# A change to a kernel

A Trainium2 kernel in Tile. Each change is traced through the code before it is run; then its result is given, and at the end why.

## The inputs

From the reference program:

~~~python
D_MODEL = 1024
BATCH = 1
SEQ = 256
DEPTH = 2
GRID_W = 64
CTX_LEN = 256
Q_BLOCK = 128
ROPE_THETA = 10000.0
NORM_EPS = 1e-6
N_MOD = 6
GQA_HEADS = 8
GQA_KV_HEADS = 2
GQA_GROUP = GQA_HEADS // GQA_KV_HEADS
GQA_HEAD_DIM = 64
GQA_WIDTH = GQA_HEADS * GQA_HEAD_DIM
LRU_WIDTH = 512
LRU_BLOCKS = 8
LRU_BLOCK_W = LRU_WIDTH // LRU_BLOCKS
CONV_WIDTH = 4
CONV_PAD = (1, 2)
LRU_C = 8.0
MLA_HEADS = 8
MLA_NOPE = 64
MLA_ROPE = 32
MLA_V = 64
MLA_Q_LORA = 384
MLA_KV_LORA = 256
MLA_WIDTH = MLA_HEADS * MLA_V
N_BRANCHES = 3
IN_WIDTHS = (GQA_WIDTH, GQA_KV_HEADS * GQA_HEAD_DIM, GQA_KV_HEADS * GQA_HEAD_DIM, LRU_WIDTH, LRU_WIDTH,
             MLA_Q_LORA, MLA_KV_LORA, MLA_ROPE, N_BRANCHES * D_MODEL)
IN_WIDTH = sum(IN_WIDTHS)
N_EXPERTS = 16
N_GROUPS = 4
EXPERTS_PER_GROUP = N_EXPERTS // N_GROUPS
TOPK_GROUPS = 1
GROUP_SCORE_TOPK = 2
TOP_K = 2
EXPERT_FF = 512
ROUTED_SCALE = 1.0
kernel_name = 'hybrid_gqa_rglru_mla_moe_prefix'
~~~

The reference program's inputs, by name, type and shape:

~~~text
x: float32 [1, 256, 1024]
c: float32 [1, 1024]
ctx: float32 [1, 256, 1024]
c_ctx: float32 [1024]
w_mod: float32 [2, 1024, 6144]
b_mod: float32 [2, 6144]
norm_mix: float32 [2, 1024]
norm_ffn: float32 [2, 1024]
w_in: float32 [2, 1024, 5536]
gqa_q_norm: float32 [2, 64]
gqa_k_norm: float32 [2, 64]
conv_w: float32 [2, 4, 512]
conv_b: float32 [2, 512]
lru_w_a: float32 [2, 2, 8, 64, 64]
lru_b_a: float32 [2, 2, 512]
lru_w_i: float32 [2, 2, 8, 64, 64]
lru_b_i: float32 [2, 2, 512]
lru_lam: float32 [2, 2, 512]
mla_q_a_norm: float32 [2, 384]
mla_w_qb: float32 [2, 384, 768]
mla_kv_a_norm: float32 [2, 256]
mla_w_kvb: float32 [2, 256, 1024]
w_branch_attn: float32 [2, 512, 1024]
w_branch_lru: float32 [2, 512, 1024]
w_branch_mla: float32 [2, 512, 1024]
w_out: float32 [2, 1024, 1024]
router_w: float32 [1024, 16]
router_bias: float32 [16]
moe_w_gate: float32 [2, 16, 1024, 512]
moe_w_up: float32 [2, 16, 1024, 512]
moe_w_down: float32 [2, 16, 512, 1024]
final_norm: float32 [1024]
~~~

## The kernel

This version passes the check below. Parts that the changes do not touch are left out, as marked.

~~~python
# ... lines 1 to 4 stand in the diff
import concourse.bass as bass
import concourse.tile as tile
from concourse import mybir
from concourse.bass import ds
F32 = mybir.dt.float32
F32R = mybir.dt.float32r
BF = mybir.dt.bfloat16
I32 = mybir.dt.int32
AF = mybir.ActivationFunctionType
OP = mybir.AluOpType
# ... lines 15 to 17 left out
D = 1024
KC = D // 128
NL = 2
EPS = 1e-6
NE = 16
# ... lines 23 to 25 left out
WG = 2048
SPLIT = 512
NS = 2
ND = NE - NS
# ... lines 30 to 32 left out
MADE = ((0,), (1,), (2,), (3,), (4,), (5, 6), (7, 8), (9, 10), (12, 13), (0, 11), (15,), (14,))
HALF = {p: (b, i) for b in range(5, 10) for i, p in enumerate(MADE[b])}
KEPT = (4, 8)
ROWS = {b: 128 * i for i, b in enumerate((0, 9, 1, 2, 3, 5, 6, 7, 10, 11))}
NROW = 128 * len(ROWS)
PROW = [ROWS.get(p, 0) if p < 5 else ROWS.get(HALF[p][0], 0) + 64 * HALF[p][1] for p in range(ND)]
PCAP = [0 if (p if p < 5 else HALF[p][0]) in KEPT else n for p, n in enumerate(DCAP)]
LISTED = (11, 10, 5, 1), (6, 2, 9, 0), (7, 3, 4, 8)
N0 = (5, 4)
NW = (4, 6, 6)
# ... lines 43 to 57 left out
class Net:
    def __init__(self, tc, ins, out, ctx):
        self.tc, self.nc, self.I, self.out, self.ctx = tc, tc.nc, ins, out, ctx
        e = ctx.enter_context
        self.const = e(tc.tile_pool(name="const", bufs=1))
        self.small = e(tc.tile_pool(name="small", bufs=4))
        self.wp = e(tc.tile_pool(name="wp", bufs=4))
        self.ps = e(tc.tile_pool(name="ps", bufs=1, space=PSUM))
# ... lines 66 to 72 stand in the diff
    def c(self, name):
        o, w = _OFF[name]
        return self.cp[:, o:o + w]
    def acc(self):
        return self.ps.tile([128, 512], F32, name="acc", bufs=4)
    def at(self):
        return self.ps.tile([128, 512], F32, name="at", bufs=2)
    def tp(self):
        return self.ps.tile([128, 512], F32, name="tp", bufs=2)
    def load(self, src, k):
# ... lines 83 to 85 left out
        w = self.wp.tile([128, WG], F32, name="w")
# ... lines 87 to 91 left out
    def copy(self, out, in_):
        self.flip ^= 1
        if self.flip:
            self.nc.scalar.copy(out, in_)
        else:
            self.nc.vector.tensor_copy(out, in_)
# ... lines 98 to 100 left out
    def fill(self):
        self.credit += self.rate
        while self.credit >= 1:
            self.credit -= 1
            next(self.units, None)
    def drain(self):
        for _ in self.units:
            pass
    @contextmanager
    def in_order(self, engine):
        bb = self.nc.cur_bb.bb
        n = len(bb.instructions)
        yield
        ins = [i for i in bb.instructions[n:] if i.engine == engine]
        for a, b in zip(ins, ins[1:]):
            self.tc.add_manual_dep(b, a.name, mybir.DependencyInfo(mybir.DependencyClass.NoSync,
                                                                   mybir.DependencyReason.DATA), reason="in_order")
    def mm3(self, acc, ah, al, bh, bl, start, stop):
        nc = self.nc
        nc.tensor.matmul(acc, ah, bh, start=start, stop=False)
        nc.tensor.matmul(acc, ah, bl, start=False, stop=False)
        nc.tensor.matmul(acc, al, bh, start=False, stop=stop)
    def rstd(self, ss, n, width, out=None):
        nc = self.nc
        v = self.small.tile([128, 8], F32, name="rv")
        r = self.small.tile([128, 8], F32, name="rr") if out is None else out
# ... lines 127 to 129 left out
    def split(self, src):
# ... lines 131 to 134 left out
        nc.scalar.copy(h, src)
        nc.vector.tensor_sub(l, src, h.bitcast(F32))
        return h, l
    def proj_pairs(self, parts, lh, ll, evac):
        n = parts[0][0].shape[2]
        kc = sum(h.shape[1] for h, _ in parts)
        for pair in ((2, 3), (0, 1)):
            accs = {t: self.acc() for t in pair}
            kk = 0
            for h, l in parts:
                for k in range(h.shape[1]):
                    for t in pair:
# ... lines 147 to 151 left out
            for t in pair:
# ... lines 153 to 158 left out
    def proj_tok(self, ws, lh, ll, tiles, evac, first=0, pre=()):
        accs = {t: self.acc() for t in tiles}
        n = ws[0].shape[2]
        kc = sum(w.shape[1] for w in ws)
# ... lines 163 to 165 left out
        for w in ws:
            for k0 in range(0, w.shape[1], step):
                h, l = pre.pop(0) if pre else self.split(w[:, k0:min(k0 + step, w.shape[1])])
                for k in range(h.shape[1]):
                    for t in tiles:
                        a = slice((t - first) * 128, (t - first + 1) * 128)
# ... lines 172 to 176 left out
    def proj_ch(self, w, hh, hl, t0, bank=None):
        nc = self.nc
        a = (bank or self.acc)()
# ... lines 180 to 189 left out
    def setup(self):
# ... lines 191 to 208 left out
        self.xd = self.dr.tile([512, D], F32, name="xd")
        self.h2d = self.dr.tile([512, D], F32, name="h2d")
        self.yd = self.dr.tile([NROW + 1, D], F32, name="yd")
        self.hp4, self.hn4, self.hba, self.hbi = (const.tile([128, 16], F32, name=n)
                                                  for n in ("hp4", "hn4", "hba", "hbi"))
        with self.pool("setup", side="right") as T:
# ... lines 215 to 221 left out
            nc.scalar.activation(x, z, AF.Exp, scale=-1.0)
# ... lines 223 to 237 left out
    def mod_steps(self, l, g):
# ... lines 239 to 241 left out
        ps = self.at() if (l, g) == (0, 1) else self.acc()
# ... lines 243 to 261 left out
        if g:
            X = self.const.tile([128, 2, 8], F32, name=f"mod{l}{g}")
# ... lines 264 to 283 left out
    def norm_r(self, x, junk):
        ss = self.small.tile([128, 1], F32, name="ss")
# ... lines 286 to 291 left out
    def first_in(self, hp, hh, hl):
        nc = self.nc
        xT = hp.tile([128, 8, 512], F32, name="xT")
# ... lines 295 to 304 left out
        def turn(t):
            x = xs[t]
            self.norm_x(x, x, hp.tile([128, D], F32, name="junk"))
            for k0 in (0, 4):
                tp = self.tp()
                for k in range(4):
                    nc.tensor.transpose(tp[:, k * 128:(k + 1) * 128], x[:, (k0 + k) * 128:(k0 + k + 1) * 128],
                                        self.ident)
                self.copy(xT[:, k0:k0 + 4, t * 128:(t + 1) * 128], tp.rearrange("p (k q) -> p k q", q=128))
# ... lines 314 to 336 left out
        def parts(n, w, k, m):
# ... lines 338 to 450 left out
    def gqa_in(self, l, G, T, hh, hl, tiles, pre):
# ... lines 452 to 460 left out
        gs = G.tile([128, 64], F32, name="gs")
# ... lines 462 to 516 left out
        if l:
            qs = []
            self.proj_tok(pre[0], hh, hl, tiles, lambda *a: qs.append(a), pre=pre[1])
            pairs = self.proj_pairs(self.split_kv(l), hh, hl, put_kv)
# ... lines 521 to 627 left out
    def mla_in(self, l, M, T, hh, hl, tiles):
# ... lines 629 to 650 left out
        def flip(src, n, nt, g, dh, dl):
# ... lines 652 to 666 left out
    def mla_half(self, l, half, T, tiles, om):
# ... lines 668 to 686 left out
        def flip(src, dst, tl):
# ... lines 688 to 715 left out
    def branch(self, l, b, o, T, th, m, mh=None, ml=None, ws=None):
# ... lines 717 to 741 left out
    def after_mix(self, l, XP, tiles, mh, ml, x, h2, ws, oh=None):
        nc = self.nc
        nt = len(tiles)
        rt = self.routing_tiles(XP, l, nt)
        rw = self.c("rw").rearrange("p (k e) -> p k e", e=NE)
        with self.pool("am", side="left" if l else "right") as T:
            G = {}
            xT = {1: T.tile([128, 8, 256], F32, name="xT")} if l else {}
            def rows(s):
# ... lines 751 to 762 left out
                full = [128, 8, NE]
# ... lines 764 to 771 left out
            ssq = {}
            def proj(s, n):
                cols = slice(n * 512, (n + 1) * 512)
                def put(t, a):
# ... lines 776 to 778 left out
                    if n == 0:
                        ssq[t] = self.small.tile([128, 2], F32, name="ssq")
                    nc.scalar.activation(y, x[t][:, cols], AF.Square, accum_out=ssq[t][:, n:n + 1])
                self.proj_tok(ws[n], mh, ml, (2 * s, 2 * s + 1), put, tiles[0])
            def flip(s, n):
                if s not in xT:
                    xT[s] = T.tile([128, 8, 256], F32, name="xT")
# ... lines 786 to 862 left out
    def routing_tiles(self, pool, l, nt):
# ... lines 864 to 868 left out
        if l == 0:
            r["idx"] = pool.tile([128, 12], I32, name="ridx")
            r["idx1"] = pool.tile([128, 1], I32, name="ridx1")
            r["tok"] = pool.tile([128, len(KEPT), 4], F32, name="rtok")
            r["ws"] = pool.tile([128, len(KEPT)], F32, name="rws")
# ... lines 874 to 879 left out
            r["slot"] = pool.tile([128, NE // 2], I32, name="rslot")
        return r
    def choose(self, T, rt, lg, i0):
# ... lines 883 to 888 left out
        nc.scalar.activation(th, lg, AF.Tanh, scale=0.5)
# ... lines 890 to 923 left out
        pr, w1, w2, tot = tl("pr", NE), tl("w1", 1), tl("w2", 1), tl("tot", 1)
        V.tensor_mul(pr, o1, sc)
        V.tensor_reduce(w1, pr, axis=AX.X, op=OP.add)
        V.tensor_mul(pr, o2, sc)
        V.tensor_reduce(w2, pr, axis=AX.X, op=OP.add)
        V.tensor_add(tot, w1, w2)
        V.reciprocal(tot, tot)
        V.tensor_mul(rt["w1"][:, t2], w1, tot)
        V.tensor_mul(rt["w2"][:, t2], w2, tot)
        if "idx" not in rt:
            V.tensor_mul(rt["we"], o1, rt["w1"].to_broadcast([128, 2, NE]))
            V.tensor_mul(pr, o2, rt["w2"].to_broadcast([128, 2, NE]))
# ... lines 936 to 952 left out
    def parts(self, T, w, out):
# ... lines 954 to 960 left out
    def found(self, T, ps, idx, tok=None, ws=None):
# ... lines 962 to 978 left out
        fg, on, po1, wv = (big[:, o + i * nb:o + (i + 1) * nb] for i in range(4))
# ... lines 980 to 986 left out
        V.tensor_tensor_scan(po1, on, fl1, 0.0, op0=OP.mult, op1=OP.add)
# ... lines 988 to 1009 left out
    def slot_tokens(self, T, out, src, idx):
        V = self.nc.vector
        f4 = None
        for i, s in enumerate(src):
# ... lines 1014 to 1023 left out
        V.tensor_copy(idx, f)
# ... lines 1025 to 1029 left out
    def slots(self, T, P, rt):
# ... lines 1031 to 1034 left out
        def listed(P, bs, ranks):
            ps = self.at()
            outs = [ps[:, 10 * i:10 * i + (5 * len(MADE[b]) if b in KEPT else 2)] for i, b in enumerate(bs)]
            for b, o in zip(bs, outs):
                self.tokens(marked(P, ranks(b)), o, tw[b] if b in KEPT else self.toki)
            for b, o in zip(bs, outs):
                i = KEPT.index(b) if b in KEPT else None
                self.found(P, o, rt["idx"][:, b:b + 1],
                           *(() if i is None else (rt["tok"][:, i], rt["ws"][:, i:i + 1])))
# ... lines 1044 to 1061 left out
        full = [128, ND, ND]
        V.scalar_tensor_tensor(ky, cn, float(NE), self.c("adj"), op0=OP.mult, op1=OP.add)
        kd = ky[:, NS:]
        V.tensor_tensor(cm, kd[:, None, :].to_broadcast(full), kd[:, :, None].to_broadcast(full), op=OP.is_gt)
        V.tensor_reduce(rk, cm, axis=AX.X, op=OP.add)
        V.tensor_tensor(pm, rk[:, :, None].to_broadcast(full), self.c("iota")[:, None, :ND].to_broadcast(full),
                        op=OP.is_equal)
        pt = pm.rearrange("p e q -> p q e")
        V.tensor_tensor(cm, pt, self.c("iota")[:, None, NS:].to_broadcast(full), op=OP.mult)
# ... lines 1071 to 1082 left out
        V.tensor_mul(we, rt["oh1"], rt["w1"].to_broadcast([128, nt, NE]))
        V.tensor_mul(pr, rt["oh2"], rt["w2"].to_broadcast([128, nt, NE]))
        V.tensor_add(we, we, pr)
        o, tw = 0, {}
        for b in KEPT:
            lp = MADE[b]
# ... lines 1089 to 1096 left out
        self.parts(P, pr[:, :, :o], wt[..., 2:])
        tw = {b: wt[:, :, i:i + n] for b, (i, n) in tw.items()}
        def ranks(b):
            p = MADE[b][0]
            return r2 if b == 9 else rt["rm"][:, :, p - ND:p - ND + 1] if b > 9 else rp[:, :, p:p + len(MADE[b])]
# ... lines 1102 to 1104 left out
        T = P
        cap = T.tile([128, NE], F32, name="xcap")
        V.memset(cap[:, :NS], 128.0)
        V.tensor_mul(cm, pm, self.c("dcap")[:, None, :].to_broadcast(full))
        V.tensor_reduce(cap[:, NS:], cm, axis=AX.X, op=OP.add)
        self.extras(0, rt, cn, cap, T.tile([128, XR], F32, name="xp2"))
        base, most = (T.tile([128, NE], F32, name=n) for n in ("xrb", "xrc"))
        for e in range(NS):
            V.memset(base[:, e:e + 1], float(ROWS[11 - e]))
        V.memset(most[:, :NS], 128.0)
        for dst, name in ((base, "prow"), (most, "pcap")):
            V.tensor_mul(cm, pm, self.c(name)[:, None, :].to_broadcast(full))
# ... lines 1117 to 1124 left out
        for i, o in enumerate((rt["oh1"], rt["oh2"])):
# ... lines 1126 to 1130 left out
    def wtile(self):
        p = self.wq[self.wi % len(self.wq)]
        self.wi += 1
        return p.tile([128, WG], F32, name="w")
    def wload(self, src, k):
        w = self.wtile()
        self.nc.sync.dma_start(w, src)
        return w.rearrange("p (k n) -> p k n", k=k)
    def gather(self, T, idx, n, name="xg", bufs=None, src=None):
        xg = T.tile([128, D], F32, name=name, bufs=bufs)
        self.nc.gpsimd.indirect_dma_start(out=xg[:n], out_offset=None, in_=self.h2d if src is None else src,
                                          in_offset=bass.IndirectOffsetOnAxis(ap=idx, axis=0))
        return xg
    def onehot(self, T, cols, name, wt=None):
# ... lines 1145 to 1148 left out
        for t in range(nt):
            for i, (c, s) in enumerate(cols):
                n = s.stop - s.start
                if wt is None:
# ... lines 1153 to 1166 left out
    def pick_early(self, h2, oh):
        nc = self.nc
        tps = [self.tp(), self.tp()]
        for t in range(4):
            for i, tp in enumerate(tps):
# ... lines 1172 to 1178 left out
    def full_x(self, T):
# ... lines 1180 to 1182 left out
        def put(k0, t3):
            nc.scalar.copy(xh[:, k0:k0 + 4], t3)
            nc.vector.tensor_sub(xl[:, k0:k0 + 4], t3, xh[:, k0:k0 + 4].bitcast(F32))
        return xh, xl, put
    def full_gather(self, T, T2, idx, *name):
        return self.full_turned(T, self.gather(T2, idx, 128, *name))
    def full_turned(self, T, xg):
        nc = self.nc
        xh, xl, put = self.full_x(T)
        for k0 in (0, 4):
            tp = self.tp()
            for k in range(4):
# ... lines 1195 to 1214 stand in the diff
        tp = self.tp()
        for k in range(4):
            nc.tensor.transpose(tp[:, k * 128:(k + 1) * 128], act[:, k * 128:(k + 1) * 128], self.ident)
# ... lines 1218 to 1232 stand in the diff
            for k in range(4):
# ... lines 1234 to 1251 stand in the diff
        nc = self.nc
        tp = self.tp()
        for k in range(4):
            nc.tensor.transpose(tp[:, k * 64:(k + 1) * 64], act[64:, k * 128:(k + 1) * 128], self.ident[64:, 64:])
        return nc.vector.tensor_copy(aT[:, :, 64 * j:64 * j + 64], tp[:, :256].rearrange("p (k q) -> p k q", q=64))
    def outputs(self, aT, wd, acc, turns=False):
        ya = []
        for k, n in [(k, n) for n in range(2) for k in range(4)] if turns else [(k, n) for k in range(4) for n in range(2)]:
            if k == 0:
                ya.append(acc())
            for j, w in enumerate(wd):
                self.nc.tensor.matmul(ya[n][64 * j:64 * j + 64], aT[:, k, 64 * j:64 * j + 64],
                                      w[k // 2][:, k % 2, n * 512:(n + 1) * 512],
                                      start=k == 0, stop=k == 3, tile_position=(0, 64 * j))
        return ya
    def places(self, T, cols, wt):
# ... lines 1268 to 1274 left out
        nc.scalar.copy(ot, tp[:, :n * 128].rearrange("p (t q) -> p t q", t=n))
# ... lines 1276 to 1280 left out
        for i, (_, s) in enumerate(cols):
            nc.vector.tensor_copy(w[s], a[s, i:i + 1])
        return ot, w
    def weighted(self, yh, yl, ya, w):
        nc = self.nc
        for n in range(2):
            nc.scalar.activation(yh[:, n], ya[n], AF.Copy, scale=w)
            nc.vector.scalar_tensor_tensor(yl[:, n], ya[n], w, yh[:, n].bitcast(F32), op0=OP.mult, op1=OP.subtract)
    def gated(self, T, y, ya, w, gate):
# ... lines 1290 to 1296 stand in the diff
    def spread(self, ot, tok):
        self.nc.vector.tensor_tensor(ot, self.c("place")[:, None].to_broadcast([128, 4, 128]),
                                     tok[:, :, None].to_broadcast([128, 4, 128]), op=OP.is_equal)
        return ot
    def scatter(self, ys, put, bank):
        for t in (2, 3, 0, 1):
            for n in range(2):
                a = bank()
                for i, (yh, yl, ot) in enumerate(ys):
                    self.nc.tensor.matmul(a, ot[:, t], yh[:, n], start=i == 0, stop=False)
                    self.nc.tensor.matmul(a, ot[:, t], yl[:, n], start=False, stop=i == len(ys) - 1)
                put(t, n, a)
                yield
    NAMES = ("moeg", "moeu", "moed")
    def expert_loads(self, l, wq):
        self.wi, self.wq, self.loaded = 0, wq, collections.deque()
        gu, dn = self.NAMES[:2], self.NAMES[2:]
        if l:
            order = [(m, e) for e in range(0, NE + 2, 2) for m, e in (*((m, e) for m in gu), *((m, e + i - 2) for i in range(2) for m in dn),
                                                                     *((m, e + 1) for m in gu)) if 0 <= e < NE]
        else:
            order = [(m, e) for e in range(NS) for m in self.NAMES]
        return (self.wload(self.I[m][l, e, h], 2 if m in dn else 4) for m, e in order for h in range(2))
    def early(self, n):
        for _ in range(n):
            self.loaded.append(next(self.granules))
    def loads(self, n):
        return [self.loaded.popleft() if self.loaded else next(self.granules) for _ in range(n)]
    def expert_at(self, l, e, names=NAMES):
        return [[self.wload(self.I[m][l][ds(e, 1), h].rearrange("a p n -> p (a n)"), 2 if m == "moed" else 4)
                 for h in range(2)] for m in names]
    def moe0(self, rt, x, h2, hs, wa):
        nc = self.nc
        eng = [mybir.EngineType.SP]
        with ExitStack() as st:
            e = st.enter_context
            w2, T = e(self.pool("w2", N0[1])), e(self.pool("moe", 2))
            self.wq += [w2] * N0[1]
# ... lines 1335 to 1346 stand in the diff
                c = x[t][:, n * 512:(n + 1) * 512]
                nc.vector.tensor_add(c, c, a)
# ... lines 1349 to 1375 stand in the diff
                place(k0, t3)
            next(slots)
            for t in (2, 3):
                nc.gpsimd.dma_start(self.h2d[t * 128:(t + 1) * 128], h2[t])
            xg = self.gather(T, rt["idx1"], 128, "yh", 1)
            zero = T.tile([128, D], F32, name="yl", bufs=1)
            nc.vector.memset(zero[0:1], 0.0)
            nc.gpsimd.dma_start(self.yd[NROW:NROW + 1], zero[0:1])
# ... lines 1384 to 1444 stand in the diff
                        fl = self.small.tile([128, 2], F32, name="ssq")
                        gate[q] = gs[:, i * D:(i + 1) * D]
                        nc.vector.tensor_copy(fl[:, 0:1], rt["idx"][:, q:q + 1])
                        nc.vector.tensor_scalar(fl[:, 1:2], fl[:, 0:1], 256.0, None, op0=OP.is_ge)
# ... lines 1449 to 1454 stand in the diff
                for i in range(2):
# ... lines 1456 to 1470 stand in the diff
            X = e(self.pool("ex"))
            ctl = rt["ctl"]
            cnt = self.counter(T2)
            self.wi, self.wq = 0, [w2] * N0[1] + [wa] * 5
            n = nc.values_load(ctl[0:1, 0:1], min_val=0, max_val=XB[0])
            with self.tc.For_i(0, n, 1) as i:
                ex = nc.values_load(ctl[0:1, ds(i + 1, 1)], engines=eng, min_val=0, max_val=NE - 1)
                wx = self.expert_at(0, ex)
# ... lines 1479 to 1481 left out
                tw = X.tile([128, 4, 5], BF, name="xtw")
                ix, ws, tok = X.tile([128, 1], I32, name="ix"), X.tile([128, 1], F32, name="xw"), X.tile([128, 4], F32, name="xt")
                nc.vector.tensor_tensor(oh, self.c("place")[:, None].to_broadcast(fs), rc.to_broadcast(fs), op=OP.is_equal)
                nc.vector.tensor_copy(tw[..., :2], self.toki)
                self.parts(X, wc.rearrange("p t o -> p (t o)"), tw[..., 2:])
                ps = self.at()[:, :5]
                self.tokens(oh, ps, tw)
# ... lines 1489 to 1498 stand in the diff
    def counter(self, T):
        cnt = T.tile([128, 1], F32, name="cnt", bufs=1)
        self.nc.vector.memset(cnt, 0.0)
        return cnt
    def extra(self, T, rt, cnt, *weights):
        V = self.nc.vector
        ls = rt["ls"]
# ... lines 1506 to 1517 left out
        for i, src in enumerate((rt["rm"],) + weights):
            out.append(T.tile([128, nt, 1], F32, name=f"ex{i}", bufs=1))
# ... lines 1520 to 1522 left out
        return out
    def moe1(self, rt, x):
        nc = self.nc
        V = nc.vector
        self.spx.close()
        At, Bt = self.modAB[1, 2], self.modAB[1, 1]
        with ExitStack() as st:
# ... lines 1530 to 1536 stand in the diff
                for i in range(4):
                    k = k0 + i
                    a, b = At[:, 1, k:k + 1], Bt[:, 1, k:k + 1]
                    if i % 2:
                        nc.scalar.activation(xT[:, k], t3[:, i], AF.Identity, scale=a, bias=b)
                    else:
                        V.tensor_scalar(xT[:, k], t3[:, i], a, b, op0=OP.mult, op1=OP.add)
            def inputs(cols):
                xT = T.tile([128, 8, 128], F32, name="xT")
                r = rt["r"].rearrange("p (t o) -> p t o", o=1)
                for k0, t3 in self.pick(x, self.onehot(T, cols, "oh", [r] * len(cols)), self.tp):
                    put(xT, k0, t3)
                return xT
            def fetch(xg, idx):
                nc.gpsimd.indirect_dma_start(out=xg, out_offset=None, in_=self.h2d,
                                             in_offset=bass.IndirectOffsetOnAxis(ap=idx, axis=0))
            def fetched(xT, xg):
                for k0 in (0, 4):
                    tp = self.tp()
                    for k in range(4):
                        nc.tensor.transpose(tp[:, k * 128:(k + 1) * 128], xg[:, (k0 + k) * 128:(k0 + k + 1) * 128],
                                            self.ident)
                    put(xT, k0, tp.rearrange("p (k q) -> p k q", q=128))
                    yield
            def gated(ya, w, m):
                yh, yl = (T.tile([128, 2, 512], F32R, name=f"y{p}", bufs=1) for p in "hl")
                for n in range(2):
                    c = slice(n * 512, (n + 1) * 512)
                    yo = T.tile([128, 512], F32, name="act", bufs=3)
                    V.scalar_tensor_tensor(yo[:m], ya[n][:m], w[:m], g2[:m, c], op0=OP.mult, op1=OP.mult)
                    nc.scalar.copy(yh[:m, n], yo[:m])
                    V.tensor_sub(yl[:m, n], yo[:m], yh[:m, n].bitcast(F32))
                return yh, yl
            def add(y, ot, m, last):
                for t in range(2):
                    for n in range(2):
                        r = res[t][n] if m == 128 else self.at()
                        for i, v in enumerate(y):
                            nc.tensor.matmul(r, ot[:m, t], v[:m, n], start=m < 128 and i == 0, stop=last and i == 1)
# ... lines 1576 to 1582 left out
            fn, order = x[1], ExitStack()
            def gain():
                for n in range(2):
# ... lines 1586 to 1590 left out
                    nc.scalar.copy(fn[:, n * 512:(n + 1) * 512], a)
                    yield
            def out(p, aT, rate, *first):
                ot, w = self.places(T, columns(p), rt["we"][:, :, 2 * p:2 * p + 2])
                dn = self.loads(4)
                y = gated(self.outputs(aT, (dn[:2], dn[2:]), self.at, True), w, 128)
                self.feed(rate, *first, add(y, ot, 128, p == NE // 2 - 1))
            nxt = inputs(columns(0))
            xn = [T.tile([128, D], F32, name=f"y{p}", bufs=1) for p in "hl"]
            nc.scalar.activation(xn[0], x[0], AF.Copy, scale=rt["r"][:, 0:1])
# ... lines 1601 to 1605 left out
            for p in range(NE // 2):
                if 0 < p < NE // 2 - 1:
                    fetch(x[(p + 1) % 2], rt["slot"][:, p + 1:p + 2])
                xT = nxt
                g = self.loads(4)
                if p == 0:
                    act = self.half_in(T, xT[:, :, :64], (g[:2], g[2:]), self.at)
                else:
                    prev, a1 = aT, act
                    act = self.half_in(T, xT[:, :, :64], (g[:2], g[2:]), self.at, lambda: self.turned(prev, a1, 1))
                if p + 1 < NE // 2:
                    nxt = T.tile([128, 8, 128], F32, name="xT")
                if p:
                    out(p - 1, aT, 0.13, fetched(nxt, x[(p + 1) % 2]) if p + 1 < NE // 2 else gain())
                g = self.loads(4)
                if p == 0:
                    res = [[self.acc(), self.acc()] for _ in x]
                    for t, xt in enumerate(x):
                        for n in range(2):
                            nc.tensor.matmul(res[t][n], self.ident, xt[:, n * 512:(n + 1) * 512], start=True, stop=False)
                    fetch(x[1], rt["slot"][:, 1:2])
                aT, a0 = T.tile([128, 4, 128], F32, name="aT", bufs=1), act
                act = self.half_in(T, xT[:, :, 64:], (g[:2], g[2:]), self.at, lambda: self.turned(aT, a0, 0))
                self.drain()
                if p == 0:
                    for _ in fetched(nxt, x[1]):
                        pass
                    self.slots1(T, rt, T.tile([128, D], F32, name="yl", bufs=1))
                    order.enter_context(self.in_order(mybir.EngineType.PE))
            self.turned(aT, act, 1)
            out(p, aT, 0)
            self.drain()
            order.close()
# ... lines 1639 to 1641 left out
            with self.tc.For_i(0, n, 1) as i:
                ex = nc.values_load(ctl[0:1, ds(i + 1, 1)], engines=[mybir.EngineType.SP], min_val=0, max_val=NE - 1)
                ws = self.expert_at(1, ex)
                rc, wc = self.extra(T, rt, cnt, rt["we"])
                cols = [(rc, slice(0, 128))]
                aT = T.tile([128, 4, 128], F32, name="aT", bufs=1)
                self.slot_tokens(T, self.tp(), [rc], rt["slot"][:, :1])
                fetch(x[0], rt["slot"][:, :1])
                xT = T.tile([128, 8, 128], F32, name="xT")
                for _ in fetched(xT, x[0]):
                    pass
                self.turned(aT, self.half_in(T, xT[:, :, :64], ws, self.at), 0)
                ot, w = self.places(T, cols, wc)
                self.feed(0, add(gated(self.outputs(aT, [ws[2]], self.at), w, 64), ot, 64, True))
                self.drain()
            for t in range(2):
                y = T.tile([128, D], F32, name=("yh", "yl")[t], bufs=1)
                s2 = self.small.tile([128, 2], F32, name="ssq")
                ss = self.small.tile([128, 1], F32, name="ss")
                for n in range(2):
                    yo = T.tile([128, 512], F32, name="act", bufs=3)
                    nc.scalar.activation(yo, res[t][n], AF.Square, accum_out=s2[:, n:n + 1])
# ... lines 1664 to 1667 left out
                r = self.rstd(ss, 1, D)
                nc.scalar.activation(y[:, :512], y[:, :512], AF.Copy, scale=r[:, 0:1])
# ... lines 1670 to 1675 left out
    def pool(self, name, bufs=1, **kw):
        return self.tc.tile_pool(name=name, bufs=bufs, reuse_waits="tile", **kw)
    def layer(self, l, first, mix, hh, hl, pre, finish):
        nc = self.nc
        need_ctx = l == 0
        tiles = list(range(4)) if need_ctx else [2, 3]
        t0 = tiles[0] * 128
        n = 512 - t0
        if l:
            w2 = first.enter_context(self.pool("w2p", NW[0], side="right"))
            self.granules = self.expert_loads(1, [w2] * NW[0])
        mg = ExitStack()
        MT = mg.enter_context(self.pool("mt", 2))
        MM = mg.enter_context(self.pool("mm"))
# ... lines 1690 to 1695 left out
        def ahead(gen, n):
            for _ in range(n):
                ready.append(next(gen))
                yield
        def turn(gen):
            while True:
                yield ready.popleft() if ready else next(gen)
        def pair(pool, b):
            return tuple(pool.tile([128, 4, n], F32R, name=f"o{p}{b}") for p in "hl")
        with self.pool("o0") as O0:
            o0 = pair(O0, 0)
            with self.pool("lruz") as Z:
# ... lines 1708 to 1718 left out
                right = ExitStack()
                o1 = pair(right.enter_context(self.pool("o1", side="right")) if l else MM, 1)
# ... lines 1721 to 1734 left out
        else:
            o2 = pair(mg.enter_context(self.pool("o2")), 2)
        self.feed(FILL[l][2], *rest, self.branch(l, 1, o1, MT, known(1) if l else turn(gates[1]), m))
        with self.pool("mla") as M:
            with self.pool("mla1", 2) as T:
                self.mla_in(l, M, T, hh, hl, tiles)
            with self.pool("mla2", 2) as T:
                for half in range(2):
                    self.mla_half(l, half, T, tiles, o2)
        self.drain()
        right.close()
        if l:
            mh, ml = hh[:, :, n:], hl[:, :, n:]
            XP, w2 = (right.enter_context(self.pool(*a, side="right")) for a in (("xp",), ("w2a", NW[1])))
            self.wq += [w2] * NW[1] + [self.wp] * 4
            wb = [self.load(self.I["wb"][l, 2, i], 16) for i in range(2)]
            ws = [self.wout(l, 0)]
            self.early(4)
        else:
            mh, ml, wb = hh, hl, None
            g2 = [MM.tile([128, 4, n], F32, name=f"o{p}1") for p in "hl"]
            ths[2] = [g2[dt // 4][:, dt % 4] for dt in range(8)]
            XP, w2 = (right.enter_context(self.pool(*a, side="right")) for a in (("xp",), ("w2a", N0[0])))
# ... lines 1758 to 1765 left out
        else:
            ws = [self.wout(l, n) for n in range(2)]
# ... lines 1768 to 1792 left out
    def run(self):
        nc = self.nc
        self.setup()
        mix, hh, hl = self.hpair(True)
        with self.pool("hpool") as hp:
            self.mods = (s for l, g in ((0, 1), (0, 2), (1, 0), (1, 1), (1, 2)) for s in self.mod_steps(l, g))
            pre = self.first_in(hp, hh, hl)
        def between(x):
            mix, hh, hl = self.hpair()
            wq = self.load_q(1)
            with self.pool("cmb") as T:
                for t in (2, 3, 0, 1):
                    if t >= 2:
                        nc.sync.dma_start(self.xd[t * 128:(t + 1) * 128], x[t])
                    if t == 0:
                        pre = wq, [self.split(wq[0][:, k:k + 1]) for k in range(4)]
                    self.next_h(T, x[t], t, 1, hh, hl)
            return mix, hh, hl, pre
        with ExitStack() as first:
            state = self.layer(0, first, mix, hh, hl, pre, between)
            self.layer(1, first, *state, None)
# ... lines 1814 to 1905 left out
def kernel(**inputs):
# ... lines 1907 to 1911 left out
    ins = {n[3:-5]: nc.dram_tensor(n, a.shape, mybir.dt.from_np(a.dtype), kind="ExternalInput").ap()
# ... lines 1913 to 1918 left out
~~~

## The check

Each version is built for the chip and then run in the instruction-level simulator with its race detector on. The run must end, and the outputs must be finite and agree with the reference within bounds. A version can fail by a data race, a semaphore race, a deadlock, NaN or inf, wrong values, a read of memory that it has not written, or a refusal by the build. The simulator fills memory that was never written with NaN and refuses most reads of bytes that still belong to an earlier tile. Tile gives a tile its slot at its first write; tiles of one tag take their slots in the order in which the code first writes them, while other ready work may be reordered; a deadlock over slots is found when the kernel is built. The race detector takes semaphore waits and drains, with what follows from them, as order. Queue order serves between TensorE's matmuls and transposes, except in the row-tile case below; on another engine it does not order a compute instruction's write after an earlier compute instruction's read, whatever the distance. It also counts as data races, when nothing orders them, two engines on one PSUM bank and 32-partition quadrant, reads included; two matmuls from different row tiles of one tiling mode into one bank and quadrant; and two Pool instructions in which different Q7 cores both read or both write the same 16 partitions, the cores being counted from each operand's start partition. A wait on an engine's compute instruction covers its earlier compute instructions. Most reads of SBUF or PSUM bytes last written under another tensor's name are refused, padding included.

## Change 1, to the kernel above

~~~diff
--- before.py
+++ after.py
@@ -1,4 +1,5 @@
 import collections
+import functools
 import itertools
 import math
 from contextlib import ExitStack, contextmanager
@@ -66,7 +67,7 @@
         self.dr = e(tc.tile_pool(name="dr", bufs=1, space=DRAM))
         self.spx = ExitStack()
         self.sp = self.spx.enter_context(self.pool("split", 4))
-        self.flip, self.acts = 0, 2
+        self.flip = 0
         self.modAB, self.norms = {}, {}
         self.units, self.rate, self.credit = iter(()), 0, 0
         self.ready = collections.deque()
@@ -1195,20 +1196,23 @@
                 nc.tensor.transpose(tp[:, k * 128:(k + 1) * 128], xg[:, (k0 + k) * 128:(k0 + k + 1) * 128], self.ident)
             put(k0, tp.rearrange("p (k q) -> p k q", q=128))
         return xh, xl
-    def full_in(self, T, x, ws, acc):
+    def full_in(self, T, x, ws, acc, mid=None, late=None):
         nc = self.nc
         xh, xl = x
         ga, ua = acc(), acc()
-        for a, w2 in ((ga, ws[0]), (ua, ws[1])):
+        for i, (a, w2) in enumerate(((ga, ws[0]), (ua, ws[1]))):
             for k in range(8):
+                for call in {4: (mid,), 10: (late,)}.get(8 * i + k, ()):
+                    if call:
+                        call()
                 h, lo = self.split(w2[k // 4][:, k % 4:k % 4 + 1])
                 self.mm3(a, xh[:, k], xl[:, k], h[:, 0], lo[:, 0], k == 0, k == 7)
                 self.fill()
-        act = T.tile([128, 512], F32, name="act")
+        act = T.tile([128, 512], F32, name="act", bufs=3)
         nc.scalar.activation(act, ga, AF.Silu)
         nc.vector.tensor_mul(act, act, ua)
         return act
-    def down(self, T, act, wd, acc):
+    def full_middle(self, T, act):
         nc = self.nc
         ah = T.tile([128, 4, 128], F32R, name="ah", bufs=1)
         al = T.tile([128, 4, 128], F32R, name="al", bufs=1)
@@ -1218,15 +1222,17 @@
         t3 = tp.rearrange("p (k q) -> p k q", q=128)
         nc.scalar.copy(ah, t3)
         nc.vector.tensor_sub(al, t3, ah.bitcast(F32))
+        return ah, al
+    def down(self, T, middle, wd, acc):
+        ah, al = middle
         ya = [acc(), acc()]
         for k in range(4):
             for n in range(2):
                 h, lo = self.split(wd[k // 2][:, k % 2:k % 2 + 1, n * 512:(n + 1) * 512])
                 self.mm3(ya[n], ah[:, k], al[:, k], h[:, 0], lo[:, 0], k == 0, k == 3)
         return ya
-    def half_gather(self, T, idx):
-        nc = self.nc
-        xg = self.gather(T, idx, 128)
+    def half_turned(self, T, xg):
+        nc = self.nc
         xT = T.tile([128, 8, 128], F32, name="xT", bufs=1)
         for k0 in (0, 4):
             tp = self.tp()
@@ -1234,18 +1240,19 @@
                 nc.tensor.transpose(tp[:, k * 128:(k + 1) * 128], xg[:, (k0 + k) * 128:(k0 + k + 1) * 128], self.ident)
             self.copy(xT[:, k0:k0 + 4], tp.rearrange("p (k q) -> p k q", q=128))
         return xT
-    def half_in(self, T, xT, ws, acc, mid=None):
+    def half_in(self, T, xT, ws, acc, mid=None, late=None):
         nc = self.nc
         a = acc()
         for k in range(8):
-            if k == 4 and mid:
-                mid()
+            for call in {4: (mid,), 6: (late,)}.get(k, ()):
+                if call:
+                    call()
             for i in range(2):
                 nc.tensor.matmul(a[i * 64:i * 64 + 64], xT[:, k], ws[i][k // 4][:, k % 4], start=k == 0, stop=k == 7,
                                  tile_position=(0, i * 64))
                 self.fill()
                 self.fill()
-        act = T.tile([128, 512], F32, name="act", bufs=self.acts)
+        act = T.tile([128, 512], F32, name="act", bufs=3)
         self.made = (nc.scalar.activation(act[64:], a[:64], AF.Silu), nc.vector.tensor_mul(act[64:], act[64:], a[64:]))
         return act
     def turned(self, aT, act, j):
@@ -1290,7 +1297,7 @@
         nc = self.nc
         yh, yl = y
         for n in range(2):
-            yo = T.tile([128, 512], F32, name="act")
+            yo = T.tile([128, 512], F32, name="act", bufs=3)
             nc.vector.scalar_tensor_tensor(yo, ya[n], w, gate[:, n * 512:(n + 1) * 512], op0=OP.mult, op1=OP.mult)
             done = nc.scalar.copy(yh[:, n], yo), nc.vector.tensor_sub(yl[:, n], yo, yh[:, n].bitcast(F32))
         return done
@@ -1335,12 +1342,11 @@
             S = e(self.pool("sl"))
             P = hs.enter_context(self.pool("pk", side="right"))
             slots = self.slots(S, P, rt)
-            todo = []
             def pair(h, l):
                 return tuple(T.tile([128, 2, 512], F32R, name=n, bufs=b) for n, b in (h, l))
             def put1(t, n, a):
                 c = slice(n * 512, (n + 1) * 512)
-                z = T.tile([128, 512], F32, name="act")
+                z = T.tile([128, 512], F32, name="act", bufs=3)
                 nc.vector.tensor_mul(z, a, g2[t // 2][:, c])
                 (nc.vector if n else nc.gpsimd).tensor_tensor(x[t][:, c], x[t][:, c], z, op=OP.add)
             def put2(t, n, a):
@@ -1349,27 +1355,22 @@
                 if n:
                     self.norms[t] = self.norm_r(x[t], junk)
             staged = itertools.cycle(("yh", "yl"))
-            def out(*new):
-                for f, b in todo:
-                    ya = f()
-                    if b in KEPT:
-                        i = len(kept)
-                        if i:
-                            w = wa.tile([128, WG], F32, name="w").bitcast(F32R).rearrange("p (a n c) -> p a n c", a=2, n=2)
-                            y = w[:, 0], w[:, 1]
-                        else:
-                            y = pair(("yh", 1), ("yl", 1))
-                        kept.append(y)
-                        gated[:] = self.gated(T, y, ya, rt["ws"][:, i:i + 1], gate[b])
-                    elif b is not None:
-                        y = T.tile([128, 2, 512], F32, name=next(staged), bufs=1)
-                        for n in range(2):
-                            nc.scalar.copy(y[:, n], ya[n])
-                        nc.scalar.dma_start(self.yd[ROWS[b]:ROWS[b] + 128], y.rearrange("p n c -> p (n c)"))
-                todo[:] = new
+            def out(ya, b):
+                if b in KEPT:
+                    i = len(kept)
+                    if i:
+                        w = wa.tile([128, WG], F32, name="w").bitcast(F32R).rearrange("p (a n c) -> p a n c", a=2, n=2)
+                        y = w[:, 0], w[:, 1]
+                    else:
+                        y = pair(("yh", 1), ("yl", 1))
+                    kept.append(y)
+                    gated[:] = self.gated(T, y, ya, rt["ws"][:, i:i + 1], gate[b])
+                else:
+                    y = T.tile([128, 2, 512], F32, name=next(staged), bufs=1)
+                    for n in range(2):
+                        nc.scalar.copy(y[:, n], ya[n])
+                    nc.scalar.dma_start(self.yd[ROWS[b]:ROWS[b] + 128], y.rearrange("p n c -> p (n c)"))
             kept, gate, gated = [], {}, []
-            def full(act, wd, b):
-                return lambda: self.down(T, act, wd, self.acc), b
             xh, xl, place = self.full_x(T)
             next(slots)
             for k0, t3 in rt["pick"]:
@@ -1384,61 +1385,79 @@
             ws = self.loads(6)
             act = self.full_in(T, (xh, xl), (ws[:2], ws[2:4]), self.acc)
             xh, xl = self.full_turned(T, xg)
-            ya = self.down(T, act, ws[4:], self.acc)
+            ya = self.down(T, self.full_middle(T, act), ws[4:], self.acc)
             slots.send((P, T.tile([128, D], F32, name="yl", bufs=1)))
             hs.close()
             T2 = e(self.pool("moe2", 2))
             pk = ExitStack()
             P = pk.enter_context(self.pool("pk2"))
-            out((lambda: ya, 11))
-            out()
+            out(ya, 11)
             ws = self.loads(6)
             act = self.full_in(T, (xh, xl), (ws[:2], ws[2:4]), self.acc)
-            out(full(act, ws[4:], 10))
             for _ in range(2):
                 slots.send(P)
             pk.close()
-            pairs, parts = {}, {}
+            out(self.down(T, self.full_middle(T, act), ws[4:], self.acc), 10)
             def expert(p):
                 return nc.values_load(rt["perm"][0:1, p:p + 1], engines=eng, min_val=0, max_val=NE - 1)
-            downs = {}
-            def half(act, b, i):
-                def run():
-                    if b not in parts:
-                        parts[b] = T2.tile([128, 4, 128], F32, name="aT", bufs=1), []
-                    aT, w = parts[b]
-                    self.made += (self.turned(aT, act, i),)
-                    w.append(i)
-                    return self.outputs(aT, [downs[q][0] for q in MADE[b]], self.acc) if len(w) == 2 else None
-                return run
+            seen, todo = [], []
             for p in ORDER:
+                for b in ([HALF[p][0]] if p in HALF else []) + ([p] if p < 5 else []):
+                    todo.append((p, b, b not in seen))
+                    seen.append(b)
+            got, ins, exs, downs, mids = {}, {}, {}, {}, {}
+            def fetch(b):
+                got[b] = self.gather(T2, rt["idx"][:, b:b + 1], 128)
+            def inputs(b):
+                ins[b] = self.full_turned(T, got[b]) if b < 5 else self.half_turned(T2, got[b])
+            def turn(p, b, act):
+                if b < 5:
+                    mids[b] = self.full_middle(T, act)
+                    return
+                if b not in mids:
+                    mids[b] = T2.tile([128, 4, 128], F32, name="aT", bufs=1)
+                self.made += (self.turned(mids[b], act, HALF[p][1]),)
+            def weights(b):
+                for q in MADE[b]:
+                    if q not in downs:
+                        downs[q] = self.expert_at(0, exs[q], self.NAMES[2:])[0]
+            def finish(p, b, last):
+                if not last:
+                    return
+                weights(b)
+                out(self.down(T, mids[b], downs[p], self.acc) if b < 5 else
+                    self.outputs(mids[b], [downs[q] for q in MADE[b]], self.acc), b)
+            fetch(todo[0][1])
+            inputs(todo[0][1])
+            order = ExitStack()
+            before = None
+            for n, (p, b, first) in enumerate(todo):
+                if n == 1:
+                    order.enter_context(self.in_order(mybir.EngineType.PE))
                 if p == 2:
                     with self.pool("sl2") as S:
                         slots.send(S)
-                ex = expert(p)
-                ws = self.expert_at(0, ex, self.NAMES[:2])
-                first = p in HALF and HALF[p][0] not in pairs
-                if first:
-                    ex0 = p, ex
-                else:
-                    for q, v in ([ex0] if p in HALF else []) + [(p, ex)]:
-                        downs[q] = self.expert_at(0, v, self.NAMES[2:])
-                new = []
+                if p not in exs:
+                    exs[p] = expert(p)
+                    ws = self.expert_at(0, exs[p], self.NAMES[:2])
                 if p == KEPT[0]:
                     w = self.wtile()
                     g2 = [w[:, s * D:(s + 1) * D] for s in range(2)]
                     for s in range(2):
                         self.mod_row(g2[s], 0, 2, 2, s)
-                if p < 5:
-                    act = self.full_in(T, self.full_gather(T, T2, rt["idx"][:, p:p + 1]), ws, self.acc)
-                    new.append(full(act, downs[p][0], p))
-                if p in HALF:
-                    b, i = HALF[p]
-                    if first:
-                        pairs[b] = self.half_gather(T2, rt["idx"][:, b:b + 1])
-                    act = self.half_in(T, pairs[b][:, :, 64 * i:64 * i + 64], ws, self.acc)
-                    new.append((half(act, b, i), None if first else b))
-                out(*new)
+                late = None
+                if n + 1 < len(todo) and todo[n + 1][2]:
+                    fetch(todo[n + 1][1])
+                    late = functools.partial(inputs, todo[n + 1][1])
+                mid = before and functools.partial(turn, *before[:2], before[3])
+                if b < 5:
+                    act = self.full_in(T, ins[b], ws, self.acc, mid, late)
+                else:
+                    i = HALF[p][1]
+                    act = self.half_in(T, ins[b][:, :, 64 * i:64 * i + 64], ws, self.acc, mid, late)
+                if before:
+                    finish(*before[:3])
+                before = p, b, b < 5 or not first, act
                 if p == KEPT[0]:
                     gs = self.wtile()
                     for i, q in enumerate(KEPT):
@@ -1449,6 +1468,7 @@
                         nc.vector.tensor_scalar(fl[:, 0:1], fl[:, 0:1], 256.0, None, op0=OP.is_lt)
                         nc.vector.tensor_scalar(gate[q], g2[0], fl[:, 0:1], None, op0=OP.mult)
                         nc.vector.scalar_tensor_tensor(gate[q], g2[1], fl[:, 1:2], gate[q], op0=OP.mult, op1=OP.add)
+            weights(before[1])
             ys = {t: [] for t in (2, 3, 0, 1)}
             for t in ys:
                 w = wa.tile([128, WG], F32, name="w")
@@ -1456,15 +1476,20 @@
                     ys[t].append(w[:, i * D:(i + 1) * D])
                     nc.gpsimd.indirect_dma_start(out=ys[t][i], out_offset=None, in_=self.yd,
                                                  in_offset=bass.IndirectOffsetOnAxis(ap=rt["row"][:, i, t:t + 1], axis=0))
-            out()
-            for t, (y1, y2) in ys.items():
-                with ExitStack() as after:
-                    for i in (self.made[0], self.made[-1]) if t >= 2 else gated:
-                        after.enter_context(self.tc.issue_after(i.ins))
-                    nc.scalar.activation(y1, y1, AF.Copy, scale=rt["w1"][:, t])
-                    nc.vector.scalar_tensor_tensor(y1, y2, rt["w2"][:, t], y1, op0=OP.mult, op1=OP.add)
-                    nc.vector.tensor_mul(y1, y1, g2[t // 2])
-                    nc.vector.tensor_add(x[t], x[t], y1)
+            def total(t):
+                y1, y2 = ys[t]
+                nc.scalar.activation(y1, y1, AF.Copy, scale=rt["w1"][:, t])
+                nc.vector.scalar_tensor_tensor(y1, y2, rt["w2"][:, t], y1, op0=OP.mult, op1=OP.add)
+                nc.vector.tensor_mul(y1, y1, g2[t // 2])
+                nc.vector.tensor_add(x[t], x[t], y1)
+            turn(*before[:2], before[3])
+            with ExitStack() as after:
+                for i in (self.made[0], self.made[-1]):
+                    after.enter_context(self.tc.issue_after(i.ins))
+                for t in (2, 3):
+                    total(t)
+            finish(*before[:3])
+            order.close()
             ot = T2.tile([128, 8, 128], F32R, name="xT", bufs=1)
             last = [y + (self.spread(ot[:, 4 * i:4 * i + 4], rt["tok"][:, i]),) for i, y in enumerate(kept)]
             self.load_ahead(*((self.I["wq"][1, i], 4) for i in range(2)), (self.I["wkv"][1], 8))
@@ -1489,10 +1514,12 @@
                 self.found(X, ps, ix, tok, ws)
                 act = self.full_in(T, self.full_gather(T, T2, ix, "yg", 1), wx, self.acc)
                 y = pair(("xh", 2), ("xl", 2))
-                self.weighted(*y, self.down(T, act, wx[2], self.acc), ws)
+                self.weighted(*y, self.down(T, self.full_middle(T, act), wx[2], self.acc), ws)
                 ot = self.spread(T.tile([128, 4, 128], F32R, name="ot", bufs=1), tok)
                 self.feed(0, self.scatter([(*y, ot)], put1, self.at))
                 self.drain()
+            for t in (0, 1):
+                total(t)
             junk = T2.tile([128, D], F32, name="yg", bufs=1)
             self.feed(0, self.scatter(last, put2, self.acc))
             self.drain()
@@ -1530,7 +1557,6 @@
             e = st.enter_context
             w2, T = e(self.pool("w2", NW[2])), e(self.pool("moe", 2))
             self.wq += [w2] * NW[2]
-            self.acts = 3
             g2 = T.tile([128, D], F32, name="g2", bufs=1)
             self.mod_row(g2, 1, 2, 2, 1)
             def put(xT, k0, t3):
~~~

### Trace

1. Hunks in order.
- `import functools`.
- `self.acts` removed.
- `full_in` gains `mid` (index 4) and `late` (index 10); tag `act` gets bufs=3.
- `down` split into `full_middle` (ah, al bufs=1, one `tp`) and `down` (two `acc`).
- `half_gather` becomes `half_turned(T, xg)` (xT bufs=1).
- `half_in` gains `late` at k=6; `act` bufs=3.
- `gated`, `put1`: `act` bufs=3; `todo` removed.
- `out(ya, b)` is immediate.
- Experts 11, 10: direct `out`; block 10's down now stands directly after `pk.close()`.
- Main loop rebuilt over `todo`: gathers one step ahead (`xg`, T2, 2 slots), down weights loaded in `finish`, `in_order(PE)` from n=1.
- `weights(before[1])` before the `ys` gathers.
- `total(t)`; t=2,3 between last `turn` and last `finish`.
- Extras loop uses `full_middle`; `total(0)`, `total(1)` move after the loop.
- `self.acts = 3` removed in moe1.

2. Names and space. All three printed uses of `self.acts` go. `downs[q]` now holds `[0]` already, and `down` indexes `wd[k // 2]`, `outputs` `w[k // 2]`: consistent. `full_middle` returns `ah, al`. `act` in pool "moe" grows from 2 to 3 slots: 512×4 = 2048 B per partition. The pool totals cannot be formed from the printed lines. moe1 already had 3. No new operand kinds appear.

3. The `todo` list. ORDER is left out. HALF: block 5=(5,6), 6=(7,8), 7=(9,10), 8=(12,13), 9=(0,11). LISTED suggests blocks used as 5,1,6,2,9,0,7,3,4,8. p=0 yields two entries, (0,9) then (0,0), and `ws` is loaded once: `if p not in exs`. 14 positions give 15 steps. `last = b < 5 or not first` fires once per block, on the second half.

4. Is `yd` complete when the `ys` gathers read it? The gathers are traced before the final `finish`. If the last block were staged, its rows would be written after the read. In the passing code `out()` also followed the gathers, and the printed constants point the same way: LISTED ends in 4, 8 = KEPT, and ROWS has no entry for 4 or 8. The `issue_after(self.made[-1])` needs a half last, so block 8. `finish` of every earlier step runs inside the loop. Kept blocks write no `yd`, so all ten staged blocks precede the gathers.

5. PSUM `acc`, 4 slots. Step n full: ga, ua live. `mid` and `late` use `tp` only. `act` reads ga, ua, traced before `finish(n-1)` takes two more. Sequence: slots 0,1 (ga, ua), 2,3 (ya of n-1), then 0,1 for step n+1, which need Silu/mul of step n, depending only on earlier PE work. Next ya needs `out` copies of the earlier ya, also earlier. With the PE chain every release precedes the writer. `tp` (2 slots): each is evacuated right after its four transposes.

6. `act`, 3 slots. act(n-1) is read by `turn` during step n; act(n) is written at the end of step n; `gated` in `finish(n-1)` takes yo twice. Block 4 at step n-1: act(n) slot A, yo B, yo C, act(n+1) needs A or a freed yo; act(n) is read at k=4 of step n+1, before act(n+1) is written. Three slots are enough here.

7. Does `late` overwrite inputs still in use? `xh`/`xl` appear as `pair(("xh", 2), ("xl", 2))` in the same pool T, so two slots: current and next full block fit. Each `late` for a full block uses one. `xT` has bufs=1: `late` writes block b+1's xT at index 10 of the step before its first half. This is sound if that step is full and both halves of the prior half block are done. Under the PE chain, a half step followed directly by a new half block would cycle: the copy waits on matmuls k=6,7, while transposes only need `tp`; the two tp tiles fit two slots, so the transposes finish, k=6,7 run, then the copies. Even that case resolves, unless `mid` needs a tp afterwards, and `mid` (k=4) comes first. For p=0: (0,9) then (0,0): during the half, `late` makes xh for block 0; block 9's xT must not be needed after block 7's is written, which requires both 11 and 0 before block 7's halves; LISTED's 9,0,7 fits this.

8. `xg`, 2 slots: fetch(n+1) at the start of step n, read in the same step. One live at a time. Are the `idx` columns written first? fetch is one step earlier than before. The two `slots.send(P)` precede the loop; a further send is at `p == 2`, while the fetch at p=2 is for block 9 and earlier ones for 5,1,6,2, in the first two lists. The send also precedes that step's fetch. p=2 has one entry, so one send. The generator body is left out.

9. `aT` bufs=1 and ah/al bufs=1. mids[b] half: allocated in `mid` of step n+1 (second half), completed in `mid` of n+2, consumed in `finish` at end of n+2. Next half block's first turn comes at least one step later. Full: ah written in `mid` of n, consumed in `finish` of n. Consecutive fulls 3, 4 alternate cleanly.

10. Weight slots. `wq` rotates over wa (5), w2 (4) and possibly more; the opening list is left out. Per step: up to 4 gate/up granules at the start, up to 4 down granules at the end, mostly consumed at once. Live peak is lower than before, since downs are no longer held over a step. Long holders: `g2` tile (now until `total(0,1)` after the loop), `gs`, kept[1] and four `ys` in wa. wa with 5 slots: ys ×4 plus kept[1] w = 5. `weights(before[1])` loads block 8's 4 downs before the ys; any in wa are released only by `outputs` in the last `finish`. ys[2], ys[3] need slots first, and `total(2,3)` has no PE work, so `outputs` does not wait on it except via `issue_after` in the opposite direction. kept[1] is written after `outputs`.

11. Extras loop: `self.wq = [w2]*4 + [wa]*5`, six loads per trip: four w2, two wa. Live across the loop in wa: kept[1], ys[0], ys[1], and possibly g2; ys[2], ys[3] are free. That leaves two wa slots if g2 sits in w2, but then w2 has three for four loads: gate 0,1, up 0, then up 1 waits for gate 0, freed early. If g2 is in wa, one slot serves down h0 then h1: `down` reads `wd[0]` for k=0,1 wholly before `wd[1]`. Later trips reuse the traced body. `put1` already read g2 in the loop. Either placement proceeds.

12. Values. x[0], x[1] get extras first, then `total`, then `put2` whose `norm_r` follows; additions commute up to rounding. x[2], x[3] get `total` before the loop. `g2` is set at p=4, before all uses; `gate` is built after step p=4, and `finish(4)` runs a step later.

13. Weighing. No certain fault was found. Possible, in order: a slot cycle from the PE chain through unseen weight rotation, then SBUF overflow from 2 KiB more `act`. The riskiest new access is the early xT write into a one-slot tag; it is closed by `late` running after `mid` and needing only the two `tp` slots. The forecast is a pass.

Verdict before the run: it passes the check (chance of passing: 66 in 100).

### Result

The version deadlocked.

~~~text
DeadlockException: Deadlock detected!
Tile w_8311 (needed by I-8281, BassTileLoopBlock from kernel.py::1501) is waiting for a slot of tag 'w' (without tag= or offset=, a tile's tag is its name) of pool 'w2a' (bufs=5); only 4 of that tag's slots are held (by w_7787, w_8198, w_8205, w_8244), but this control-flow block can't start until as many are free as its body uses.
Tile w_9275 (needed by I-9276, InstDMACopy from kernel.py::88) is waiting for a slot of tag 'w' (without tag= or offset=, a tile's tag is its name) of pool 'wp' (bufs=4); all of that tag's slots are held by w_8256, w_8258, w_8260, w_9205.
If the tiles on a line above must be live at the same time, raise bufs= for their tag or give some of them another tag.
  line 1941, in kernel: with tile.TileContext(nc) as tc:
~~~

## Trying a fix

The first line stops the For_i block of moe0: its body uses more slots of pool w2a, passed as wa, than are free. With `[w2] * N0[1] + [wa] * 5`, the six loads of `expert_at` take four w2 tiles and two wa tiles. By order and numbering, the four holders are likely g2, `ys[0]`, `ys[1]` and `kept[1]`, all used in or after the block. One of five slots is free, and reuse inside the body does not lower the entry requirement of two. Moving `total(0)` and `total(1)` behind the loop set this off. The wp line likely follows, since later work stands behind the block. This repair reduces the body's wa use to one. Sending the last down half to w2 keeps the late totals.

~~~diff
--- before.py
+++ after.py
@@ -1497,5 +1497,5 @@
             ctl = rt["ctl"]
             cnt = self.counter(T2)
-            self.wi, self.wq = 0, [w2] * N0[1] + [wa] * 5
+            self.wi, self.wq = 0, [w2] * N0[1] + [wa]
             n = nc.values_load(ctl[0:1, 0:1], min_val=0, max_val=XB[0])
             with self.tc.For_i(0, n, 1) as i:
~~~

The six loads now go to w2 four times, wa once and w2 again. The one free wa slot suffices. The fifth w2 tile reuses the first gate half's slot, which `full_in` releases without needing any down weight. Four slots of w2 were already required at entry, and no space is added. The remaining risks are a slot shortage in another tag that this message hid, or a use of the rotation in left-out lines after the loop. A pass is likelier. Chance of passing: 80 in 100.

The patched version passed the check.

The run confirms that one `wa` load fits and that no further shortage stood behind it; it was not run on a chip. It does not confirm who held the slots, which the try guessed partly from a left-out opening list. The patch cures the fault for the check and keeps the whole change. The last down half now waits for a `w2` slot. Summing `ys[0]` and `ys[1]` before the loop would also free two.

## Why change 1 failed

The message gives the rule that decides the case: this control-flow block can't start until as many slots of pool `w2a` are free as its body's loads take. Before the change, all four `ys` were summed before the extras loop. Of the five `wa` slots at most the `g2` tile and `kept[1]` stayed held, so at least three were free.

On a chip. The build stops while the instructions are being ordered, so no program exists and nothing reaches a chip.

The trace in hindsight. Step 11 listed the likely holders and closed on the wrong rule: "If g2 is in wa, one slot serves down h0 then h1" and "Either placement proceeds." It assumed that a `For_i` body can recycle slots as unrolled code does, starting with fewer free than it uses. By the message's rule the `wa` placement fails: one free of two. Recycling inside the body is sound once its slots are free at entry: the patched version takes five tiles through the four slots of `w2`.

The printed code does not fix the placement. `put1` already kept `g2` live through the loop in the passing kernel. The change loads the down weights later, which shifts the rotation of `wtile()`, and the opening list is left out.

The new holders across the loop were `ys[0]` and `ys[1]`. Step 10's "downs are no longer held over a step" is false for `p` = 0: `weights(9)` loads `downs[0]`, and block 0 reads it again in the next step's `finish`. That did no harm here. Step 13's other suspects, the PE chain and the larger `act`, both remain in the patched version and did not fail there.

To carry over. When a change keeps a tile held across a `For_i` or another control-flow block, or makes the block's body use more slots, count for each tag the slots held across the block. It is enough that bufs minus that count covers the slots that the body uses, at entry. Reuse inside the body does not make up for slots held from outside.
